# A change to a kernel

A Trainium2 kernel in raw Bass. Each change is traced through the code before it is run; then its result is given, and at the end why.

## The inputs

From the reference program:

~~~python
D_MODEL = 1024
BATCH = 1
SEQ = 256
DEPTH = 2
N_MIXERS = 2
N_ATTN_LAYERS = (DEPTH + 1) // 2
N_HGRN_LAYERS = DEPTH // 2
ATT_HEADS = 16
ATT_HEAD_DIM = 64
ATT_KV_HEADS = 2
Q_LORA_RANK = 256
IDX_HEADS = 8
IDX_DIM = 128
INDEX_TOPK = 256
Q_BLOCK = 128
ATT_KV_DIM = ATT_KV_HEADS * ATT_HEAD_DIM
ATT_IN_DIM = Q_LORA_RANK + 2 * ATT_KV_DIM + IDX_DIM + IDX_HEADS
HGRN_EXPAND = 128
HGRN_HEADS = D_MODEL // HGRN_EXPAND
HGRN_F_DIM = HGRN_HEADS * HGRN_EXPAND
HGRN_V_DIM = D_MODEL // HGRN_HEADS
HGRN_CHUNK = 64
HGRN_IN_DIM = 2 * HGRN_F_DIM + D_MODEL + D_MODEL
D_FF = -(-8 * D_MODEL // (3 * 256)) * 256
ROPE_THETA = 500000.0
ATT_ROT_DIM = ATT_HEAD_DIM // 4
IDX_ROT_DIM = IDX_DIM // 4
DEEPNORM_ALPHA = (2 * DEPTH) ** 0.25
DEEPNORM_BETA = (8 * DEPTH) ** -0.25
LN_EPS = 1e-5
RMS_EPS = 1e-6
DEPTH_2 = 1
CHUNK = 64
GLA_HEADS = 4
GLA_DK = 128
GLA_DV = 256
GLA_LOWRANK = 16
GLA_GATE_TEMP = 16.0
MLA_HEADS = 8
MLA_Q_LORA = 384
MLA_KV_LORA = 256
MLA_NOPE = 128
def setup_inputs(seed=0):
    out = dict(first_inputs(seed))
    for name, value in second_inputs(seed + 1).items():
        if name != "x":
            out[name + "_2"] = value
    return out
def setup_inputs(seed=0):
    import zlib
    import numpy as np
    out = dict(_drawn_inputs(seed))
    spreads = {}
    factors = {'att_g_cq': 7.5,
     'att_g_ik': 7.673,
     'att_b_ik': 8.0,
     'hgrn_g_norm': 7.647,
     'gla_norm_2': 27.536,
     'q_norm_2': 8.0,
     'kv_norm_2': 8.0,
     'b_gate_2': 8.0,
     'post_mix_norm_2': 3.307,
     'pre_ffn_norm_2': 3.423,
     'post_ffn_norm_2': 17.106,
     'b_a2_2': 3.976}
    for name, (base, spread) in spreads.items():
        noise = np.random.default_rng([zlib.crc32(name.encode()), seed]).standard_normal(out[name].shape)
        drawn = base * np.exp(spread * noise) if base else spread * noise
        out[name] = __import__('jax').numpy.asarray(drawn.astype(out[name].dtype))
    for name, factor in factors.items():
        out[name] = (out[name] * factor).astype(out[name].dtype)
    return out
~~~

## The kernel

This version passes the check below. Parts that the changes do not touch are left out, as marked.

~~~python
import math
import numpy as np
import concourse.bass as bass
from concourse import mybir
from contextlib import ExitStack
F32 = mybir.dt.float32
F32R = mybir.dt.float32r
BF16 = mybir.dt.bfloat16
I32 = mybir.dt.int32
ALU = mybir.AluOpType
ACT = mybir.ActivationFunctionType
AX = mybir.AxisListType
T = 256
D = 1024
P = 128
# ... lines 16 to 44 left out
        self.sem, self.n, self.read = sem, 0, {}
# ... lines 46 to 50 left out
    def due(self, engine, k=1):
# ... lines 52 to 75 left out
        both = np.stack([gate.reshape(KD, P, NF // 2, 256), up.reshape(KD, P, NF // 2, 256)], axis=3)
# ... lines 77 to 138 left out
def build(nc, A, out, marks):
    ctx = ExitStack()
    at = [SCRATCH + 128]
    with ctx:
# ... lines 143 to 251 left out
        ps = ctx.enter_context(nc.psum_tensor("ps", [P, 8, 512], F32))
# ... lines 253 to 274 left out
        iq_rot, iqt_ps, iqt_done, ix_ps, relu_done, q_copied, taken, best = signals(
            "iq_rot iqt_ps iqt_done ix_ps relu_done q_copied taken best")
# ... lines 277 to 368 left out
        def rows_t(pe, n, t, bank, k_hi, k_lo, start, stop, src=None, halves=(0, 1)):
# ... lines 370 to 481 left out
            dve.wait_ge(dve_step.sem, dve_step.now())
            V.tensor_tensor(apart, apart, far, ALU.mult).then_inc(dve_step.sem, dve_step.up())
            dve.wait_ge(dve_step.sem, dve_step.now())
            for l, d in enumerate(MASKED[1:]):
                V.tensor_scalar(ge[:, l, :], apart, float(d), None, ALU.is_ge).then_inc(dve_step.sem, dve_step.up())
            dve.wait_ge(dve_step.sem, dve_step.now())
            V.tensor_copy(lmask[:, 1, :], ge[:, 0, :])
            V.tensor_tensor(lmask[:, 2:, :], ge[:, 1:, :], ge[:, :5, :], ALU.subtract
            ).then_inc(dve_step.sem, dve_step.up())
            dve.wait_ge(lb_exp.sem, lb_exp.due(dve))
            top = lb_x[:, 16:24]
            V.tensor_scalar(gt[:, 0:16], gt[:, 0:16], -1.0, None, ALU.mult)
            V.tensor_tensor(top, lb_x[:, 0:8], lb_x[:, 8:16], ALU.add).then_inc(dve_step.sem, dve_step.up())
            dve.wait_ge(dve_step.sem, dve_step.now())
            V.reciprocal(top, top).then_inc(dve_step.sem, dve_step.up())
            dve.wait_ge(dve_step.sem, dve_step.now())
            V.tensor_tensor(lb_x[:, 0:8], lb_x[:, 0:8], top, ALU.mult).then_inc(dve_step.sem, dve_step.up())
            dve.wait_ge(dve_step.sem, dve_step.now())
            V.tensor_tensor(lb_x[:, 8:16], lb_x[:, 8:16], top, ALU.mult).then_inc(dve_step.sem, dve_step.up())
            dve.wait_ge(dve_step.sem, dve_step.now())
            V.tensor_tensor(lb, lb_x[:, 0:8], lb_x[:, 8:16], ALU.add).then_inc(dve_step.sem, dve_step.up())
            dve.wait_ge(dve_step.sem, dve_step.now())
            V.tensor_tensor(lb, lb, lb_x[:, 0:8], ALU.subtract).then_inc(dve_step.sem, dve_step.up())
            dve.wait_ge(dve_step.sem, dve_step.now())
            V.tensor_scalar(one_lb, lb, -1.0, 1.0, ALU.mult, ALU.add).then_inc(dve_step.sem, dve_step.up())
        def two(x, c):
            return x[:, 2 * c:2 * c + 2, :]
        def bank2(b):
            return ps[:, b, :].rearrange("p (k t) -> p k t", k=2)
        def bank4(b):
            return ps[:, b, :].rearrange("p (k n) -> p k n", k=4)
        def setup_x_act(act):
            nc.scalar.preload_act_table_set("natural_log_exp_and_others")
            setup_loads(act)
            act.wait_ge(xt_in, 16)
            for c in range(4):
                nc.scalar.activation(two(xh, c), two(x_raw, c), ACT.Copy).then_inc(xh_done.sem, xh_done.up())
            act.wait_ge(stage_in[0], 16)
            for c in range(4):
                part = (c * QUARTER, (c + 1) * QUARTER)
                ins = nc.scalar.activation(tile_of(wh, 0, *part), tile_of(stage, 0, *part), ACT.Copy)
                if c < 3:
                    ins.then_inc(first_hi.sem, first_hi.up())
                else:
                    ins.then_inc(hi_done, 1)
        def x_lo(dve, c, src):
            dve.wait_ge(xh_done.sem, xh_done.due(dve))
            V.tensor_tensor(two(xl, c), two(src, c), two(xh, c).bitcast(F32), ALU.subtract
            ).then_inc(x_ready.sem, x_ready.up())
        def rope(engine, step, done, scratch, x, cs, heads, half):
            cos, sin = (cs[c].unsqueeze(1).to_broadcast([P, heads, half]) for c in range(2))
            lo_, up = x[:, :, 0:half], x[:, :, half:2 * half]
            m = [scratch[:, j, 0:heads * half].rearrange("p (h f) -> p h f", h=heads) for j in range(4)]
            engine.tensor_tensor(m[0], lo_, cos, ALU.mult)
            engine.tensor_tensor(m[1], up, sin, ALU.mult)
            engine.tensor_tensor(m[2], up, cos, ALU.mult)
            engine.tensor_tensor(m[3], lo_, sin, ALU.mult).then_inc(step.sem, step.up())
            engine.wait_ge(step.sem, step.now())
            engine.tensor_tensor(lo_, m[0], m[1], ALU.subtract)
            engine.tensor_tensor(up, m[2], m[3], ALU.add).then_inc(done.sem, done.up())
            engine.wait_ge(done.sem, done.now())
        def rope_ps(dve, done, x, cos, sin, half, to, m_ps, m_sb, scale=None):
            lo_, up = x[..., 0:half], x[..., half:2 * half]
            def times(out_, y, c):
                if scale is None:
                    return V.tensor_tensor(out_, y, c, ALU.mult)
                return V.scalar_tensor_tensor(out=out_, in0=y, scalar=scale, in1=c, op0=ALU.mult, op1=ALU.mult)
            times(m_ps[0], lo_, cos)
            times(m_sb[0], up, sin)
            times(m_ps[1], up, cos)
            step(dve, times(m_sb[1], lo_, sin))
            V.tensor_tensor(to[..., 0:half], m_ps[0], m_sb[0], ALU.subtract)
            V.tensor_tensor(to[..., half:2 * half], m_ps[1], m_sb[1], ALU.add).then_inc(done.sem, done.up())
        def cs_q(t):
            return trig[:, 0, t, 0:ROT], trig[:, 1, t, 0:ROT]
        def cs_i(t):
            return trig[:, 0, t, ROT:24], trig[:, 1, t, ROT:24]
        def heads_of(b, f):
            return ps[:, b:b + 2, :].rearrange("p b (h f) -> p (b h) f", f=f)
        def keep_warm(bank, count, c=0):
# ... lines 562 to 568 stand in the diff
            for c in range(4):
                pe.wait_ge(first_lo.sem, c + 1)
                pe.wait_ge(x_ready.sem, x_ready.due(pe))
                for m in range(2):
                    for k in range(2 * c, 2 * c + 2):
                        o = k * 256 + m * P
                        last = mm3(ps[:, CQ_BANK[m], 0:T], (tile_of(wh, 0, o, o + P), tile_of(wl, 0, o, o + P)),
                                   (xh[:, k, :], xl[:, k, :]), k == 0, k == KD - 1)
            last.then_inc(used, 1)
            low_ready(pe, 1)
            for t in range(2):
                x = slice(t * P, (t + 1) * P)
                for k in range(KD):
                    o = k * IW
                    last = mm3(ps[:, 1, t * T:t * T + IW], (xh[:, k, x], xl[:, k, x]),
                               (tile_of(wh, 1, o, o + IW), tile_of(wl, 1, o, o + IW)), k == 0, k == KD - 1)
            last.then_inc(used, 1)
            def query(n, t, bank, first=None):
                low_ready(pe, n)
                x = slice(t * P, (t + 1) * P)
                for c in range(2):
                    for k in range(2):
                        o = k * D + c * 512
                        last = mm3(ps[:, bank[c], :], (hh[:, 20 + k, x], hl[:, k, x]),
                                   (tile_of(wh, n, o, o + 512), tile_of(wl, n, o, o + 512)), k == 0, k == 1)
                    if first and c == 0:
                        last.then_inc(first.sem, first.up())
                return last
            def index_turn(t):
                pe.wait_ge(iq_done.sem, iq_done.due(pe))
                for h in range(IH):
                    last = nc.tensor.transpose(ps[:, 4 + 2 * t + h // 4, h % 4 * P:(h % 4 + 1) * P],
                                               iq[:, t, h * P:(h + 1) * P], ident[:])
                    if h % 4 == 3:
                        last.then_inc(iqt_ps.sem, iqt_ps.up())
            def keys_part(t, ks):
                x = slice(t * P, (t + 1) * P)
                for k in ks:
                    o = k * 256
                    last = mm3(ps[:, 2, t * T:(t + 1) * T], (xh[:, k, x], xl[:, k, x]),
                               (tile_of(wh, 3, o, o + T), tile_of(wl, 3, o, o + T)), k == 0, k == KD - 1)
                return last
            pe.wait_ge(cq_ready.sem, cq_ready.due(pe))
            pe.wait_ge(sq_done.sem, sq_done.due(pe))
            for t in range(2):
                for k in range(2):
                    last = mm(ps[:, 3, t:t + 1], cqt[:, k, t * P:(t + 1) * P], mean_hd[:, 0:1], start=k == 0, stop=k == 1)
            last.then_inc(ss_ps.sem, ss_ps.up())
            query(2, 1, (6, 7)).then_inc(iq_ps.sem, iq_ps.up())
            query(2, 0, (4, 5)).then_inc(used, 1)
            index_turn(1)
            pe.wait_ge(rs_cq.sem, 1)
            pe.wait_ge(kis_ready.sem, kis_ready.due(pe))
            for t in range(2):
                last = nc.tensor.transpose(ps[:, 3, P + t * P:2 * P + t * P], kis[:, t, :], ident[:])
            last.then_inc(kt_ps.sem, kt_ps.up())
            pe.wait_ge(kt_ready.sem, kt_ready.due(pe))
            late = (1, 3, 6, 7)
            for h in range(IH):
                if h % 4 == 0:
                    pe.wait_ge(iqt_done.sem, iqt_done.due(pe))
                last = mm(ps[:, late[h // 2], h % 2 * T:(h % 2 + 1) * T], iqt[:, h, P:T], kit, start=True, stop=True)
                if h % 2:
                    last.then_inc(ix_ps.sem, ix_ps.up())
            index_turn(0)
            low_ready(pe, 3)
            keys_part(0, range(0, 4))
            pe.wait_ge(iqt_done.sem, iqt_done.due(pe, 2))
            for h in range(IH):
                last = mm(ps[:, 4 + h // 4, h % 4 * P:(h % 4 + 1) * P], iqt[:, h, 0:P], kit[:, 0:P], start=True, stop=True)
                if h % 4 == 3:
                    last.then_inc(ix_ps.sem, ix_ps.up())
            pe.wait_ge(scored.sem, 1)
            query(4, 1, (6, 7), q_ps).then_inc(q_ps.sem, q_ps.up())
            keys_part(0, range(4, KD))
            keys_part(1, range(KD)).then_inc(used, 1)
            query(4, 0, (1, 3), q_ps).then_inc(used, 1)
            def query_turn(t, hs):
                for h in hs:
                    last = nc.tensor.transpose(ps[:, Q_BANK[h // 2], h % 2 * T + t * P:h % 2 * T + (t + 1) * P],
                                               q[:, t, h * P:(h + 1) * P], ident[:])
# ... lines 650 to 656 stand in the diff
            for gr in range(KVH):
                for t in range(2):
                    last = nc.tensor.transpose(ps[:, 2, gr * T + t * P:gr * T + (t + 1) * P],
                                               kd[:, t, gr, :, :].rearrange("p a b -> p (a b)"), ident[:])
# ... lines 661 to 667 stand in the diff
                if i == 0:
                    pe.wait_ge(kpad_done.sem, kpad_done.due(pe))
                    pe.wait_ge(sel_done.sem, 1)
                if i < 3:
                    pe.wait_ge(qt_done.sem, (1, 2, 4)[i])
                gr = 2 * i // (HEADS // KVH)
                own = [slice(e * HD, (e + 1) * HD) for e in range(2)]
                for e in range(2):
                    mm(ps[:, 2 * (i % 2) + e, 0:P], qt[own[e], i, 0:P], kpad[own[e], gr, e, 0:P], start=True, stop=True)
                for e in range(2):
                    last = mm(ps[:, 2 * (i % 2) + e, P:3 * P], qt[own[e], i, P:T], kpad[own[e], gr, e, :],
                              start=True, stop=True)
                return last
            def weighted(i, pt):
                gr = 2 * i // (HEADS // KVH)
                val = [kr[:, t, P + gr * HD:P + (gr + 1) * HD] for t in range(2)]
                o = [ps[e * HD:(e + 1) * HD, 6 + i % 2, :] for e in range(2)]
                for e in range(2):
                    mm(o[e][:, 0:P], val[0], pt[:, e, 0:P], start=True, stop=True)
                for e in range(2):
                    mm(o[e][:, P:T], val[0], pt[:, e, P:2 * P], start=True, stop=False)
# ... lines 689 to 695 stand in the diff
                last = rows_t(pe, t_wo + j, 0, 4, 2 * j, 2 * j, j == 0, j == 3)
            last.then_inc(y0_ps.sem, y0_ps.up())
            for j in range(4):
                rows_t(pe, t_wo + j, 1, 6, 2 * j, 2 * j, j == 0, j == 3).then_inc(used, 1)
                if j == 2:
                    flip_pe(pe, 0, 4, x_res)
        def attend_pe(pe, pairs, logits, weighted, warm=0):
            def value(i):
                pe.wait_ge(pts_done.sem, pts_done.due(pe))
                if i >= 2:
                    pe.wait_ge(x_ready.sem, x_ready.due(pe))
# ... lines 707 to 713 stand in the diff
                    logits(i + 2).then_inc(lg_ps.sem, lg_ps.up())
                pe.wait_ge(pn_ready.sem, pn_ready.due(pe))
                if i >= 1:
                    pe.wait_ge(pts_done.sem, pts_done.seen(pe) + 1)
                for e in range(2):
                    for c in range(3):
                        last = nc.tensor.transpose(ps[:, 4 + e, c * P:(c + 1) * P],
                                                   lg[i % 3][:, e, c * P:(c + 1) * P], ident[:])
                last.then_inc(pt_ps.sem, pt_ps.up())
                if i >= 1:
                    value(i - 1)
            value(pairs - 1)
            nmx_ready.skip(pe, 2)
        def attend_act(act, pairs, scale, outputs):
            def exps(i):
                act.wait_ge(nmx_ready.sem, nmx_ready.due(act))
                for e in range(2):
                    for t, (c0, c1) in enumerate(((0, P), (P, 3 * P))):
                        at = 8 + 8 * (i % 2) + 2 * e + t
                        x = lg[i % 3][:, e, c0:c1]
                        ins = nc.scalar.activation(x, x, ACT.Exp, bias=small[:, at + 4:at + 5], scale=-1.0,
                                                   accum_out=small[:, 16 + at:17 + at])
                ins.then_inc(p_ready.sem, p_ready.up())
            exps(0)
            exps(1)
            for i in range(pairs):
                act.wait_ge(pt_ps.sem, pt_ps.due(act))
                nc.scalar.activation(pts[:, i % 2, :, :], ps[:, 4:6, 0:3 * P], ACT.Copy
                ).then_inc(pts_done.sem, pts_done.up())
                if i >= 1:
                    act.wait_ge(ot_ps.sem, ot_ps.due(act))
                    outputs(i - 1)
                if i + 2 < pairs:
                    exps(i + 2)
            act.wait_ge(ot_ps.sem, ot_ps.due(act))
            outputs(pairs - 1)
        def attend_dve(dve, pairs, scale, bias, outputs):
            def masked(i):
                dve.wait_ge(lg_ps.sem, lg_ps.due(dve))
                x = lg[i % 3]
                if i >= 3:
                    dve.wait_ge(pt_ps.sem, pt_ps.seen(dve) + i - 2)
                for e in range(2):
                    for t, (c0, c1) in enumerate(((0, P), (P, 3 * P))):
                        at = 12 + 8 * (i % 2) + 2 * e + t
                        ins = V.tensor_tensor_reduce(x[:, e, c0:c1], ps[:, 2 * (i % 2) + e, c0:c1], bias[:, c0:c1],
                                                     -scale, 3.0e38, ALU.add, ALU.min, small[:, at:at + 1])
                ins.then_inc(nmx_ready.sem, nmx_ready.up())
            def normalised(i):
                dve.wait_ge(p_ready.sem, p_ready.due(dve))
                at = 24 + 8 * (i % 2)
                V.reciprocal(small[:, at + 4:at + 8], small[:, at:at + 4]).then_inc(dve_step.sem, dve_step.up())
                dve.wait_ge(dve_step.sem, dve_step.now())
                for e in range(2):
                    for t, (c0, c1) in enumerate(((0, P), (P, 3 * P))):
                        x = lg[i % 3][:, e, c0:c1]
                        w = at + 4 + 2 * e + t
                        ins = V.tensor_scalar(x, x, small[:, w:w + 1], None, ALU.mult)
                ins.then_inc(pn_ready.sem, pn_ready.up())
            masked(0)
            masked(1)
            normalised(0)
            for i in range(pairs):
                if i + 2 < pairs:
                    masked(i + 2)
                if i + 1 < pairs:
                    normalised(i + 1)
                if i >= 1:
                    dve.wait_ge(oh_done.sem, oh_done.due(dve))
                    outputs(i - 1)
            pt_ps.skip(dve, pairs)
            dve.wait_ge(oh_done.sem, oh_done.due(dve))
            outputs(pairs - 1)
        def dsa_act(act):
            act.wait_ge(consts.sem, consts.due(act, 2))
            act.wait_ge(used, 1)
            act.wait_ge(c_in, 16)
            for k in range(2):
                last = nc.scalar.activation(hh[:, 20 + k, :], ps[:, CQ_BANK[k], 0:T], ACT.Copy, scale=gt[:, 44 + k:45 + k])
            last.then_inc(cqh_done.sem, cqh_done.up())
# ... lines 794 to 836 left out
            for c in range(2):
                act.wait_ge(q_ps.sem, q_ps.due(act))
                nc.scalar.activation(q[:, 1, c * 512:(c + 1) * 512], ps[:, 6 + c, :], ACT.Copy,
                                     scale=small[:, 5:6]).then_inc(q_copied.sem, q_copied.up())
# ... lines 841 to 843 left out
            def first_half(c):
                nc.scalar.activation(q[:, 0, c * 512:(c + 1) * 512], ps[:, 1 + 2 * c, :], ACT.Copy,
                                     scale=small[:, 4:5]).then_inc(q_copied.sem, q_copied.up())
# ... lines 847 to 860 left out
            for c in range(4):
                act.wait_ge(qt_ps.sem, qt_ps.due(act))
                nc.scalar.activation(two(qt, c), bank2(Q_BANK[c]), ACT.Copy).then_inc(qt_done.sem, qt_done.up())
# ... lines 864 to 984 left out
        def dsa_pool(pool):
# ... lines 986 to 988 left out
            pool.wait_ge(q_copied.sem, q_copied.due(pool, 2))
# ... lines 990 to 1005 left out
            for c in range(2):
                pool.wait_ge(q_copied.sem, q_copied.due(pool))
# ... lines 1008 to 2308 left out
~~~

## The check

Each version is built for the chip and then run in the instruction-level simulator with its race detector on. The run must end, and the outputs must be finite and agree with the reference within bounds. A version can fail by a data race, a semaphore race, a deadlock, NaN or inf, wrong values, a read of memory that it has not written, or a refusal by the build. The simulator fills memory that was never written with NaN and refuses most reads of bytes that still belong to an earlier tile.

## Change 1, to the kernel above

~~~diff
--- before.py
+++ after.py
@@ -562,7 +562,7 @@
             for _ in range(count):
                 mm(ps[:, bank, c:c + P], ident[:], ident[:], start=True, stop=True)
         CQ_BANK = (0, 3)
-        Q_BANK = (1, 3, 4, 5)
+        Q_BANK = (4, 5, 6, 7)
         def dsa_pe(pe):
             pe.wait_ge(consts.sem, consts.due(pe, 2))
             keep_warm(7, 12)
@@ -650,7 +650,6 @@
                     if t == 0 and h % 2:
                         last.then_inc(qt_ps.sem, qt_ps.up())
             pe.wait_ge(relu_sb.sem, 2)
-            pe.wait_ge(q_copied.sem, 4)
             pe.wait_ge(q_rot.sem, 1)
             query_turn(1, range(KD))
             pe.wait_ge(kd_ready.sem, kd_ready.due(pe, 2))
@@ -661,7 +660,7 @@
             last.then_inc(kd_ps.sem, kd_ps.up())
             for c in range(2):
                 if c:
-                    keep_warm(7, 4)
+                    keep_warm(0, 4, 3 * P)
                 pe.wait_ge(q_rot.sem, 2 + c)
                 query_turn(0, range(4 * c, 4 * c + 4))
             def logits(i):
@@ -689,7 +688,7 @@
                 for e in range(2):
                     last = mm(o[e][:, P:T], val[1], pt[:, e, 2 * P:3 * P], start=False, stop=True)
                 return last
-            keep_warm(7, 4)
+            keep_warm(0, 4, 3 * P)
             attend_pe(pe, HEADS // 2, logits, weighted, 11)
             pe.wait_ge(x_ready.sem, x_ready.due(pe, 2))
             for j in range(4):
@@ -707,7 +706,7 @@
                 weighted(i, pts[:, i % 2, :, :]).then_inc(ot_ps.sem, ot_ps.up())
             for i in range(2):
                 logits(i).then_inc(lg_ps.sem, lg_ps.up())
-            keep_warm(7, warm)
+            keep_warm(0, warm, 3 * P)
             for i in range(pairs):
                 if i + 2 < pairs:
                     pe.wait_ge(nmx_ready.sem, nmx_ready.due(pe))
~~~

### Trace

1. Hunks in order.
 - `Q_BANK` goes from (1, 3, 4, 5) to (4, 5, 6, 7). This moves the query transposes and ACT's four `bank2(Q_BANK[c])` reads.
 - The wait `q_copied.sem, 4` before `query_turn(1, ...)` goes.
 - `keep_warm(7, 4)` between the two `query_turn(0, ...)` calls becomes bank 0, columns 384:512.
 - The `keep_warm` before `attend_pe` changes the same way.
 - The `keep_warm(…, warm)` after the first two `logits` changes the same way; the printed call passes 11.

2. Are banks 6 and 7 free when `query_turn(1, range(KD))` writes columns 128:256 and 384:512 of them? `query(4, 1, (6, 7), q_ps)` filled them, and ACT reads both into `q[:, 1, ...]`, raising `q_copied` to 2. The pool waits `q_copied.due(pool, 2)` ahead of its rotation, and PE still waits `q_rot.sem, 1`. The line raising `q_rot` is left out, but its place as the rotation's signal carries both ACT reads. The earlier scores there are covered by `scored.sem` before `query(4, 1, ...)`.

3. Banks 4 and 5 hold the t=0 scores. They were already transpose targets, and `relu_sb.sem, 2` still stands ahead of the first write.

4. Was the removed wait needed for something else? Value 4 means that ACT has copied banks 1 and 3, where `query(4, 0, (1, 3), ...)` put its result. The transposes no longer write those banks. The next printed writer is `logits`: bank 1 at i=0, banks 2 and 3 at i=1. Before them PE waits `q_rot` 2 and 3, and the pool waits one further `q_copied` per c, reaching 3 and 4. Banks 1 and 3 are therefore drained, and the removal closes.

5. Attention start: `logits(0)` waits `qt_done` 1, `logits(1)` waits 2, `logits(2)` waits 4. At i=0, `logits(2)` comes before the probability transposes into banks 4 and 5. By then ACT has read all of banks 4 to 7. `weighted(0)` writes bank 6 and `weighted(1)` bank 7, both later still. No live query transpose is overwritten, and columns 0:256 and 256:512 of each bank cover pair 2c and 2c+1 as before.

6. The warm-ups at bank 0 before `attend_pe`: `CQ_BANK[0]` was bank 0, and its reader finished long before, since `cqt` and the whole query chain follow from it. No printed engine reads bank 0 at that point. These two calls raise no conflict among the printed lines.

7. The warm-up inside `attend_pe`: is bank 0 idle there? `logits(0)` writes `ps[:, 0, 0:384]` and `ps[:, 1, 0:384]`, then raises `lg_ps`. `logits(1)` writes banks 2 and 3. Then `keep_warm(0, 11, 3 * P)` issues eleven 128-column matmuls into `ps[:, 0, 384:512]`, on all four quadrants.

8. DVE, in `masked(0)`, waits only for the first `lg_ps` and reads `ps[:, 0, 0:128]`, then `ps[:, 0, 128:384]`, then bank 1. Its completion raises `nmx_ready`. PE first waits `nmx_ready` inside the loop, after the warm-up. Nothing on the PE queue between `logits(1)` and the warm-up waits for DVE. `qt_done` 2 comes from ACT.

9. Do disjoint columns save it? The bytes are disjoint: 384 columns against the last 128. Data is safe from the `start=True` clear too, since only bits are cleared and every logits matmul is a single start-and-stop. But the Trainium skill's PSUM page states that a TensorE write and a VectorE read in one bank and quadrant at the same time collide even at disjoint columns. The hardware does not arbitrate, and readers may get wrong data. It says to guard by bank, not by address.

10. Do the times overlap? DVE's two bank-0 reads cover 384 elements per partition plus fixed costs. PE needs only four short matmuls of `logits(1)` before reaching the warm-up. The overlap is likely, and the absence of an order is certain. With bank 7 the old warm-up touched a bank that no engine was reading: `weighted(1)` fills it later and transposes used banks 1, 3, 4, 5.

11. Later trips: `logits(2)` rewrites bank 0 only after `nmx_ready`, so the exposed pair is only the warm-up against `masked(0)`.

12. Weighing: the bank move and the removed wait hold through `q_rot`, and no count changes. The fault met is PE writing bank 0 while DVE reads it, unordered. The forecast is a PSUM bank conflict. The doubt is whether the detector judges by bank or only by bytes; by bytes alone the version would pass.

Verdict before the run: it fails with a data race (chance of passing: 36 in 100).

### Result

The version failed with a data race.

~~~text
PsumBankConflict: PSUM bank conflict (core 0): PE WRITE(ps) and the earlier DVE READ(ps) both use PSUM bank 0, partitions 0-31, and nothing orders them: the earlier instruction is DVE instruction #91 and engine PE is only synchronized with DVE instructions through #62.
Prior Instruction I-2365 : DVE TensorCopy out=[dt.float32@sbias_set+128:[[384, 128], [1, 128]]] in=[dt.float32@ps_set+128:[[4096, 128], [1, 128]]] 
Current Instruction I-3846 :  PE Matmult out=[dt.float32@ps_set+384:[[4096, 128], [1, 128]]] in=[dt.float32@ident_set:[[128, 128], [1, 128]], dt.float32@ident_set:[[128, 128], [1, 128]]] start_tensor_calc=True stop_tensor_calc=True tile_size=(128, 128) tile_position=(0, 0) 
~~~

## Trying a fix

The message pairs an earlier DVE TensorCopy, #91, reading columns 128:256 of bank 0 into `sbias`, with a PE warm-up matmul writing columns 384:512; PE knows DVE only through #62. Step 6 called bank 0 idle. `logits(0)` waits for `sel_done`, likely the signal behind that copy, but `keep_warm(0, 4, 3 * P)` stands before it twice. These lines set it off. They need a drained bank: bank 1 qualifies, since `q_rot` 2 covers `q[:, 0, 0:512]`, which ACT copied from bank 1. The warm-up inside `attend_pe` has the same slip against `masked(0)`. It can return to bank 7 only once ACT has read bank 7, so `logits(1)` must wait for `qt_done` 4. That also leaves any left-out caller with its former bank.

~~~diff
--- before.py
+++ after.py
@@ -661,5 +661,5 @@
             for c in range(2):
                 if c:
-                    keep_warm(0, 4, 3 * P)
+                    keep_warm(1, 4)
                 pe.wait_ge(q_rot.sem, 2 + c)
                 query_turn(0, range(4 * c, 4 * c + 4))
@@ -669,5 +669,5 @@
                     pe.wait_ge(sel_done.sem, 1)
                 if i < 3:
-                    pe.wait_ge(qt_done.sem, (1, 2, 4)[i])
+                    pe.wait_ge(qt_done.sem, (1, 4, 4)[i])
                 gr = 2 * i // (HEADS // KVH)
                 own = [slice(e * HD, (e + 1) * HD) for e in range(2)]
@@ -689,5 +689,5 @@
                     last = mm(o[e][:, P:T], val[1], pt[:, e, 2 * P:3 * P], start=False, stop=True)
                 return last
-            keep_warm(0, 4, 3 * P)
+            keep_warm(1, 4)
             attend_pe(pe, HEADS // 2, logits, weighted, 11)
             pe.wait_ge(x_ready.sem, x_ready.due(pe, 2))
@@ -707,5 +707,5 @@
             for i in range(2):
                 logits(i).then_inc(lg_ps.sem, lg_ps.up())
-            keep_warm(0, warm, 3 * P)
+            keep_warm(7, warm)
             for i in range(pairs):
                 if i + 2 < pairs:
~~~

Bank 1 was already a PE target at this point before the change, and its last reader is ordered through `q_rot`. The later warm-up follows all four ACT reads of the query transposes. PE has issued all of them before `logits(1)`, so the wait for 4 closes no cycle, and no count changes. The remaining risk is a left-out user of bank 6 or 7 that the first fault hid. A pass is likely. Chance of passing: 85 in 100.

The patched version passed the check.

The pass shows that the check finds no unordered use of a bank left; the patched version was not run on a chip. "These lines set it off" rests on a left-out line: the message does not say which warm-up it met, and that it was one of the first two follows only if `sel_done` is the signal behind the copy. It cures the fault and keeps the moved `Q_BANK` and the removed wait. It gives up `logits(1)` overlapping ACT's last two copies. "`logits(1)` must wait" is too strong: bank 4 is read out at `qt_done` 2. "Step 6 called bank 0 idle" drops its limit, "No printed engine". No hunk ran alone.

## Why change 1 failed

The deciding rule is in the Trainium skill's PSUM page: order is needed per bank and quadrant, not per address, so moving to unused columns does not help. Before the change these warm-ups used bank 7, which the mask copy did not read. A chip would be harmed too when the accesses overlap: that page says colliding reads mostly return wrong data.

The trace in hindsight. The forecast was right, but through another pair. Steps 7 to 9 found `masked(0)` against the third warm-up. By the printed lines that is a real second fault, not the one reported. The patched version lacks it because that warm-up is back in bank 7, behind `qt_done` 4.

Step 6 is incomplete. It limits "These two calls raise no conflict" to the printed lines, but it weighed only the reader of `CQ_BANK[0]` and missed the copy into `sbias`, whose lines are left out.

Step 11 is false: "the exposed pair is only the warm-up against `masked(0)`". At least one more pair exists.

Step 12's doubt is settled: the detector judges by bank, since the columns in the message do not meet. Steps 2 to 4 leaned on left-out lines; the pass, with the bank move and the removed wait kept, bears their conclusions out.

To carry over. When matmuls move to unused columns of a PSUM bank, list every read or write by another engine of any column of that bank in the quadrants that the matmuls write, mask copies included, and find the wait that orders each before or after them.
